# A change to a kernel

A Trainium2 kernel in Tile for eight cores. Each change is traced through the code before it is run; then its result is given, and at the end why.

## The reference

~~~python
import math
import jax, jax.numpy as jnp
from jax import lax
import numpy as np
D_MODEL = 1024
BATCH = 1
SEQ = 1024
DEPTH = 1
CHUNK = 64
N_META = 16
N_HEADS = 8
HEAD_DIM = 64
V_HEAD_DIM = 2 * HEAD_DIM
ATT_QK = N_HEADS * 2 * HEAD_DIM
ATT_V = N_HEADS * V_HEAD_DIM
CONV_CH = D_MODEL
CONV_K = 31
D_FF = 2816
FFN_CONV_K = 3
QB = 128
NEG_INF = -1e30
IN_COLS = 2 * ATT_QK + ATT_V + 2 * CONV_CH + 2 * D_MODEL
kernel_name = "hybrid_diffattn_conformer_conv_stream_block"
def _rms(x, w, eps=1e-6):
    xf = x.astype(jnp.float32)
    y = xf * lax.rsqrt(jnp.mean(xf * xf, axis=-1, keepdims=True) + eps)
    return (y * w.astype(jnp.float32)).astype(x.dtype)
def _layernorm(x, w, b, eps=1e-5):
    xf = x.astype(jnp.float32)
    mu = jnp.mean(xf, axis=-1, keepdims=True)
    xc = xf - mu
    y = xc * lax.rsqrt(jnp.mean(xc * xc, axis=-1, keepdims=True) + eps)
    return (y * w.astype(jnp.float32) + b.astype(jnp.float32)).astype(x.dtype)
def _causal_dwconv(x, w, b):
    k, c = w.shape
    y = lax.conv_general_dilated(
        x, w[:, None, :].astype(x.dtype), window_strides=(1,), padding=[(k - 1, 0)],
        dimension_numbers=('NWC', 'WIO', 'NWC'), feature_group_count=c)
    return y + b.astype(x.dtype)
def _diff_attention(q, k, v, lam, cid):
    b, lp = q.shape[0], q.shape[1]
    nblk = lp // QB
    qf = q.astype(jnp.float32) * (HEAD_DIM ** -0.5)
    kf = k.astype(jnp.float32)
    vf = v.astype(jnp.float32)
    def block(i):
        start = i * QB
        qb = lax.dynamic_slice_in_dim(qf, start, QB, axis=1)
        qc = lax.dynamic_slice_in_dim(cid, start, QB, axis=0)
        s = jnp.einsum('bqhmd,bkhmd->bhmqk', qb, kf)
        mask = cid[None, :] <= qc[:, None]
        p = jax.nn.softmax(jnp.where(mask, s, NEG_INF), axis=-1)
        a = p[:, :, 0] - lam * p[:, :, 1]
        return jnp.einsum('bhqk,bkhe->bqhe', a, vf)
    o = lax.map(block, jnp.arange(nblk))
    return jnp.moveaxis(o, 0, 1).reshape(b, lp, N_HEADS, V_HEAD_DIM)
def setup_float32(seed: int = 0) -> dict:
    key = jax.random.key(0)
    ks = jax.random.split(key, 24)
    f32 = jnp.float32
    nrm = lambda k, shape, scale: (jax.random.normal(k, shape, f32) * scale)
    gain = lambda k, shape: 1.0 + 0.05 * jax.random.normal(k, shape, f32)
    L = DEPTH
    return {
        "x": nrm(ks[0], (BATCH, SEQ, D_MODEL), 1.0),
        "meta_tokens": nrm(ks[1], (N_META, D_MODEL), 0.5),
        "norm_mix_w": gain(ks[2], (L, D_MODEL)),
        "w_in": nrm(ks[3], (L, D_MODEL, IN_COLS), D_MODEL ** -0.5),
        "lambda_q1": nrm(ks[4], (L, HEAD_DIM), 0.1),
        "lambda_k1": nrm(ks[5], (L, HEAD_DIM), 0.1),
        "lambda_q2": nrm(ks[6], (L, HEAD_DIM), 0.1),
        "lambda_k2": nrm(ks[7], (L, HEAD_DIM), 0.1),
        "subln_w": gain(ks[8], (L, V_HEAD_DIM)),
        "conv_dw_w": nrm(ks[9], (L, CONV_K, CONV_CH), CONV_K ** -0.5),
        "conv_dw_b": nrm(ks[10], (L, CONV_CH), 0.02),
        "conv_ln_w": gain(ks[11], (L, CONV_CH)),
        "conv_ln_b": nrm(ks[12], (L, CONV_CH), 0.02),
        "w_conv_out": nrm(ks[13], (L, CONV_CH, D_MODEL), CONV_CH ** -0.5),
        "w_out": nrm(ks[14], (L, D_MODEL, D_MODEL), D_MODEL ** -0.5),
        "norm_ffn_w": gain(ks[15], (L, D_MODEL)),
        "w_up": nrm(ks[16], (L, D_MODEL, 2 * D_FF), D_MODEL ** -0.5),
        "ffn_dw_w": nrm(ks[17], (L, FFN_CONV_K, 2 * D_FF), FFN_CONV_K ** -0.5),
        "ffn_dw_b": nrm(ks[18], (L, 2 * D_FF), 0.02),
        "w_down": nrm(ks[19], (L, D_FF, D_MODEL), D_FF ** -0.5),
        "norm_final_w": gain(ks[20], (D_MODEL,)),
    }
def reference_float32(x, meta_tokens, norm_mix_w, w_in, lambda_q1, lambda_k1, lambda_q2, lambda_k2,
              subln_w, conv_dw_w, conv_dw_b, conv_ln_w, conv_ln_b, w_conv_out, w_out,
              norm_ffn_w, w_up, ffn_dw_w, ffn_dw_b, w_down, norm_final_w):
    b, s, d = x.shape
    total = s + N_META
    lp = ((total + QB - 1) // QB) * QB
    meta = jnp.broadcast_to(meta_tokens[None].astype(x.dtype), (b, N_META, d))
    h = jnp.concatenate([meta, x], axis=1)
    h = jnp.pad(h, ((0, 0), (0, lp - total), (0, 0)))
    pos = jnp.arange(lp)
    cid = jnp.where(pos < N_META, 0, (pos - N_META) // CHUNK + 1)
    splits = [ATT_QK, 2 * ATT_QK, 2 * ATT_QK + ATT_V,
              2 * ATT_QK + ATT_V + 2 * CONV_CH, 2 * ATT_QK + ATT_V + 2 * CONV_CH + D_MODEL]
    for l in range(DEPTH):
        lambda_init = 0.8 - 0.6 * math.exp(-0.3 * l)
        n = _rms(h, norm_mix_w[l])
        z = n @ w_in[l]
        q, k, v, glu, g_att, g_conv = jnp.split(z, splits, axis=-1)
        lam = (jnp.exp(jnp.sum(lambda_q1[l].astype(jnp.float32) * lambda_k1[l].astype(jnp.float32)))
               - jnp.exp(jnp.sum(lambda_q2[l].astype(jnp.float32) * lambda_k2[l].astype(jnp.float32)))
               + lambda_init)
        q = q.reshape(b, lp, N_HEADS, 2, HEAD_DIM)
        k = k.reshape(b, lp, N_HEADS, 2, HEAD_DIM)
        v = v.reshape(b, lp, N_HEADS, V_HEAD_DIM)
        o = _diff_attention(q, k, v, lam, cid)
        y_att = (_rms(o, subln_w[l]) * (1.0 - lambda_init)).reshape(b, lp, ATT_V).astype(h.dtype)
        u = glu[..., :CONV_CH] * jax.nn.sigmoid(glu[..., CONV_CH:])
        u = _causal_dwconv(u, conv_dw_w[l], conv_dw_b[l])
        u = jax.nn.silu(_layernorm(u, conv_ln_w[l], conv_ln_b[l]))
        y_conv = u @ w_conv_out[l]
        m = jax.nn.sigmoid(g_att) * y_att + jax.nn.sigmoid(g_conv) * y_conv
        h = h + m @ w_out[l]
        n2 = _rms(h, norm_ffn_w[l])
        up = _causal_dwconv(n2 @ w_up[l], ffn_dw_w[l], ffn_dw_b[l])
        gate, val = jnp.split(up, 2, axis=-1)
        h = h + (jax.nn.silu(gate) * val) @ w_down[l]
    out = _rms(h, norm_final_w)
    return out[:, N_META:N_META + s]
_drawn_inputs = setup_float32
def setup_float32(seed=0):
    import zlib
    import numpy as np
    out = dict(_drawn_inputs(seed))
    spreads = {}
    factors = {'lambda_k1': 4.194,
     'lambda_q2': 4.465,
     'conv_dw_b': 4.839,
     'conv_ln_w': 2.966,
     'conv_ln_b': 8.0,
     'ffn_dw_b': 4.263,
     'subln_w': 3.628,
     'norm_ffn_w': 2.941}
    for name, (base, spread) in spreads.items():
        noise = np.random.default_rng([zlib.crc32(name.encode()), seed]).standard_normal(out[name].shape)
        drawn = base * np.exp(spread * noise) if base else spread * noise
        out[name] = __import__('jax').numpy.asarray(drawn.astype(out[name].dtype))
    for name, factor in factors.items():
        out[name] = (out[name] * factor).astype(out[name].dtype)
    return out
def setup_inputs():
    return {k: jnp.asarray(v).astype(jnp.bfloat16) for k, v in setup_float32(0).items()}
def reference(**inputs):
    out = reference_float32(**{k: v.astype(jnp.float32) for k, v in inputs.items()})
    return jax.tree.map(lambda v: v.astype(jnp.bfloat16), out)
~~~

## The kernel

This version passes the check below. Lines that stand in the diff are not repeated here, as marked.

~~~python
import concourse.bass as bass
import concourse.tile as tile
from concourse import mybir
from concourse.masks import make_identity
BF = mybir.dt.bfloat16
F32 = mybir.dt.float32
ACT = mybir.ActivationFunctionType
ALU = mybir.AluOpType
AX = mybir.AxisListType
GROUPS = [list(range(8))]
NP = 1040
CHUNKS = [(0, 400), (400, 784), (784, 1040)]
SEC = {"q": 0, "k": 1, "v": 2, "ga": 3, "gb": 4, "gatt": 5, "gconv": 6}
def input_shard_spec():
    ax = ("core_a", "core_b", "hbm")
    return {
        "conv_dw_w": (None, None, ax),
        "conv_dw_b": (None, ax),
    }
def kernel(tc, ins, outs):
    nc = tc.nc
    V, S, G, T, SY = nc.vector, nc.scalar, nc.gpsimd, nc.tensor, nc.sync
    x = ins["x"]
    out = outs[0]
    pid = SY.partition_id()
    from contextlib import ExitStack
    with ExitStack() as es:
        arena = es.enter_context(tc.tile_pool(name="arena", bufs=1))
        const = es.enter_context(tc.tile_pool(name="const", bufs=1))
        work = es.enter_context(tc.tile_pool(name="work", bufs=1))
        small = es.enter_context(tc.tile_pool(name="small", bufs=4))
        att_es = ExitStack()
        dram = es.enter_context(tc.tile_pool(name="dram", bufs=1, space=bass.MemoryType.DRAM))
        rot = att_es.enter_context(tc.tile_pool(name="rot", bufs=2))
# ... lines 35 to 53 stand in the diff
        V.memset(mhalf[:], -0.5)
        def rpow(o, i, eps):
            n = o.shape[0]
            G.tensor_single_scalar(o, i, eps, ALU.add)
            G.tensor_tensor(o, o, mhalf[:n], ALU.pow)
        xt = []
        xm = rot.tile([16, 1024], BF, name="xm", tag="xn")
        SY.dma_start(xm[:], ins["meta_tokens"][:, :])
        vec1 = const.tile([128, 128], BF, name="vec1")
        vec2 = const.tile([128, 128], BF, name="vec2")
        V.memset(vec1[:], 0.0)
        V.memset(vec2[:], 0.0)
        def rows(name, n):
# ... lines 67 to 147 stand in the diff
        V.tensor_single_scalar(lnh[:], VC1[:, 8:24], 0.5, ALU.mult)
        subw = const.tile([128, 1], F32, name="subw")
        V.tensor_single_scalar(subw[:], VC1[:, 77:78], 0.8, ALU.mult)
        wffn = VC1[:, 24:32]
        bff = VC1[:, 32:76]
        cb = VC1[:, 76:77]
        fw = [VC1[:, 80:124], VC2[:, 0:44], VC2[:, 44:88]]
        lp = const.tile([128, 2, 64], F32, name="lp")
        V.tensor_tensor(lp[:], lam4[:, 0::2, :], lam4[:, 1::2, :], ALU.mult)
        ls = const.tile([128, 2], F32, name="ls")
        V.tensor_reduce(ls[:], lp[:], AX.X, ALU.add)
        le = const.tile([128, 2], F32, name="le")
        S.activation(le[:], ls[:], ACT.Exp)
# ... lines 161 to 167 stand in the diff
            T.transpose(pc[:, g, :], cwg[:, g].rearrange("s r c -> s (r c)"), ident[0:8, 0:8])
        V.tensor_single_scalar(cw4[:], pc[:], 0.5, ALU.mult)
        m32 = const.tile([128, 32], BF, name="m32")
        V.tensor_copy(m32[0:32], ident[0:32, 0:32])
        for r in range(1, 4):
            V.tensor_copy(m32[32 * r:32 * r + 32], ident[32 * r:32 * r + 32, 32 * r:32 * r + 32])
# ... lines 174 to 200 stand in the diff
            s0 = (lo - 16) // 128
            n = (t1 - lo) // 128
# ... lines 203 to 283 stand in the diff
        for m in range(2):
            G.memset(maskq[64 * m:64 * m + 1, 0:64], -1e30)
        G.memset(maskk[:], 1.0)
        P = []
        for m in range(2):
            for a in range(2):
                t = att.tile([128, 1152], BF, name=f"P{m}{a}")
                G.memset(t[:], 0.0)
                P.append(t)
        def attend(i):
            if i < 0:
                nq, q0, nk = 16, 0, 0
            else:
                nq, q0, nk = 128, 16 + 128 * i, 128 * (i + 1)
            n = nk + 16
# ... lines 299 to 305 stand in the diff
            pieces = []
            for k0 in range(0, nk, 512):
                pieces.append((k0, min(512, nk - k0)))
            for (k0, kn) in pieces:
                for m in range(2):
                    mm = slice(64 * m, 64 * m + 64)
                    last = k0 + kn == nk
                    T.matmul(sps[m][:nq, k0:k0 + kn], qT[mm, q0:q0 + nq], kT[mm, 16 + k0:16 + k0 + kn],
                             start=True, stop=not last, skip_group_check=True)
            for m in range(2):
                mm = slice(64 * m, 64 * m + 64)
                if nk:
                    T.matmul(sps[m][:nq, nk - 64:nk], maskq[mm, :], maskk[mm, :], start=False, stop=True,
                             skip_group_check=True)
                dst = mt[m][:nq, :] if split else sps[m][:nq, nk:nk + 16]
                T.matmul(dst, qT[mm, q0:q0 + nq], kT[mm, 0:16], start=True, stop=True, skip_group_check=True)
            for m in range(2):
                Pm = P[2 * m + buf]
                nn = nk if split else n
                V.tensor_reduce(nmx[:nq, m:m + 1], sps[m][:nq, 0:nn], AX.X, ALU.max, negate=True)
            if split:
                nm2 = small.tile([128, 2], F32, name="nm2")
                for m in range(2):
                    V.tensor_reduce(nm2[:nq, m:m + 1], mt[m][:nq], AX.X, ALU.max, negate=True)
                V.tensor_tensor(nmx[:nq], nmx[:nq], nm2[:nq], ALU.min)
                l3 = small.tile([128, 2], F32, name="l3")
            for m in range(2):
                Pm = P[2 * m + buf]
                nn = nk if split else n
                S.activation(Pm[:nq, 0:nn], sps[m][:nq, 0:nn], ACT.Exp, bias=nmx[:nq, m:m + 1],
                             accum_out=l2[:nq, m:m + 1])
                if split:
                    S.activation(Pm[:nq, nk:nk + 16], mt[m][:nq, :], ACT.Exp, bias=nmx[:nq, m:m + 1],
                                 accum_out=l3[:nq, m:m + 1])
            if split:
                V.tensor_tensor(l2[:nq], l2[:nq], l3[:nq], ALU.add)
            V.reciprocal(rl[:nq], l2[:nq])
            D0 = rot.tile([128, 128], BF, name="D0")
            D1 = rot.tile([128, 128], BF, name="D1")
            V.tensor_scalar(D0[:nq, :nq], ident[:nq, :nq], rl[:nq, 0:1], None, ALU.mult)
# ... lines 346 to 360 stand in the diff
            osq = rot.tile([128, 128], F32, name="osq")
            oss = small.tile([128, 1], F32, name="oss")
            S.activation(osq[:nq], po[:nq, :], ACT.Square, scale=128 ** -0.5, accum_out=oss[:nq])
            ors = small.tile([128, 1], F32, name="ors")
# ... lines 365 to 438 stand in the diff
        att_es.close()
        rot = es.enter_context(tc.tile_pool(name="ffn", bufs=2, reuse_waits="tile"))
        wd_src = ins["w_down"][0].rearrange("(i p) c -> p i c", p=128)
        wd = []
        for b in range(11):
            off = 122880 + 4096 * b if b < 3 else 4096 * (b - 3)
            t = arena.tile([128, 2, 1024], BF, name=f"wd{b}", offset=off)
            wd.append(t)
            SY.dma_start(t[:], wd_src[:, 2 * b:2 * b + 2, :])
        wf = const.tile([128, 1024], BF, name="wf")
        SY.dma_start(wf[:], ins["norm_final_w"][:].unsqueeze(0).to_broadcast([128, 1024]))
        with tc.tile_pool(name="pa", bufs=1, space=bass.MemoryType.PSUM) as pa, \
                tc.tile_pool(name="pu", bufs=6, space=bass.MemoryType.PSUM) as pu:
            acc = pa.tile([128, 1024], F32, name="acc")
            for i in range(22):
                b, o = i // 2, 128 * (i % 2)
                p = pu.tile([128, 2, 130], F32, name="up")
                res = []
                for h in range(2):
                    for k in range(8):
                        T.matmul(p[:, h, :], wu[b, h][:, k, o:o + 128], n2[:, k, :], start=(k == 0), stop=(k == 7))
                for h in range(2):
                    ci = 22 * h + i
                    g0 = rot.tile([128, 128], F32, name=f"g0{h}")
                    S.activation(g0[:], p[:, h, 2:130], ACT.Identity, bias=bff[:, ci:ci + 1], scale=fw[2][:, ci:ci + 1])
                    g1 = rot.tile([128, 128], F32, name=f"g1{h}")
                    V.scalar_tensor_tensor(g1[:], p[:, h, 1:129], fw[1][:, ci:ci + 1], g0[:], ALU.mult, ALU.add)
                    g2 = rot.tile([128, 128], F32, name=f"g2{h}")
                    V.scalar_tensor_tensor(g2[:], p[:, h, 0:128], fw[0][:, ci:ci + 1], g1[:], ALU.mult, ALU.add)
                    res.append(g2)
                sg = rot.tile([128, 128], F32, name="sg")
                S.activation(sg[:], res[0][:], ACT.Silu)
                aT = rot.tile([128, 128], BF, name="aT")
                G.tensor_tensor(aT[:], sg[:], res[1][:], ALU.mult)
                for h in range(2):
                    T.matmul(acc[:, 512 * h:512 * h + 512], aT[:], wd[i // 2][:, i % 2, 512 * h:512 * h + 512],
                             start=(i == 0), stop=False, skip_group_check=True)
                if i == 1:
                    for j in range(8):
                        T.matmul(acc[:, 128 * j:128 * j + 128], hb[:, j, :], ident[:], start=False, stop=False,
                                 skip_group_check=True)
            fs = rot.tile([128, 1024], BF, name="fs")
            fss = small.tile([128, 1], F32, name="fss")
            S.activation(fs[:], acc[:], ACT.Square, scale=1.0 / 32, accum_out=fss[:])
            frs = small.tile([128, 1], F32, name="frs")
            rpow(frs[:], fss[:], 1e-6)
            fin = work.tile([128, 1024], BF, name="fin", tag="xl")
            V.scalar_tensor_tensor(fin[:], acc[:], frs[:], wf[:], ALU.mult, ALU.mult)
        fall = arena.tile([128, 8, 1024], BF, name="fall", offset=90112)
        with tc.collective(replica_groups=GROUPS, shared_outs=[fall[:]], sems=1) as cc:
            inc = cc.remote_dma_broadcast_einops(fall[:], fin[:], remote_sem=cc.sems[0], repeat="R p f -> S p R f")
            cc.wait_inc(cc.sems[0], inc, acquire=[fall[:]])
        o3 = out[0].rearrange("(r p) f -> p r f", p=128)
        SY.dma_start(o3[:, 0:4], fall[:, 0:4])
        S.dma_start(o3[:, 4:8], fall[:, 4:8])
~~~

## The check

Each version is built for the chip and then run in the instruction-level simulator with its race detector on. The run must end, and the outputs must be finite and agree with the reference within bounds. A version can fail by a data race, a semaphore race, a deadlock, NaN or inf, wrong values, a read of memory that it has not written, or a refusal by the build. The simulator fills memory that was never written with NaN and refuses most reads of bytes that still belong to an earlier tile. Tile gives a tile its slot at its first write; tiles of one tag take their slots in the order in which the code first writes them, while other ready work may be reordered; a deadlock over slots is found when the kernel is built.

## Change 1, to the kernel above

~~~diff
--- before.py
+++ after.py
@@ -35,19 +35,28 @@
         att = att_es.enter_context(tc.tile_pool(name="att", bufs=1))
         psum_es = ExitStack()
         pb = psum_es.enter_context(tc.tile_pool(name="pb", bufs=2, space=bass.MemoryType.PSUM))
-        ps = psum_es.enter_context(tc.tile_pool(name="ps", bufs=4, space=bass.MemoryType.PSUM))
+        pa_ = psum_es.enter_context(tc.tile_pool(name="pa_", bufs=2, space=bass.MemoryType.PSUM))
+        pf_ = psum_es.enter_context(tc.tile_pool(name="pf_", bufs=2, space=bass.MemoryType.PSUM))
+        def psa(shape, dt, name):
+            return pa_.tile(shape, dt, name=name, tag="a")
+        def psf(shape, dt, name):
+            return pf_.tile(shape, dt, name=name, tag="f")
         w_co = arena.tile([128, 8, 1024], BF, name="w_co", offset=0)
         w_o = arena.tile([128, 8, 1024], BF, name="w_o", offset=16384)
         nT = arena.tile([128, 8, NP], BF, name="nT", offset=90112)
         wi = {}
         for n, s in SEC.items():
             wi[n] = arena.tile([128, 8, 128], BF, name=f"wi_{n}", offset=106752 + 2048 * s)
-        XOFF = 121088
+        XOFF = 32768
         U4OFF = 121088
         ident = const.tile([128, 128], BF, name="ident")
         make_identity(nc, ident[:])
         ones_inv = const.tile([128, 128], BF, name="ones_inv")
-        G.memset(ones_inv[:], 1.0 / 1024)
+        V.memset(ones_inv[:], 1.0 / 1024)
+        identf = const.tile([128, 128], F32, name="identf")
+        V.tensor_copy(identf[:], ident[:])
+        onesf = const.tile([128, 128], F32, name="onesf")
+        V.memset(onesf[:], 1.0)
         eps6 = const.tile([128, 1], F32, name="eps6")
         V.memset(eps6[:], 1e-6)
         mhalf = const.tile([128, 1], F32, name="mhalf")
@@ -67,81 +76,104 @@
             a = ins[name]
             a = a[0] if len(a.shape) == 2 else a
             return a.rearrange("(r c) -> r c", c=128)
-        S.dma_start(vec1[0:8, :], rows("norm_mix_w", 8))
         for j in range(8):
-            t = arena.tile([128, 1024], BF, name=f"x{j % 4}", offset=XOFF + 2048 * (j % 4))
-            xt.append(t)
-        def load_x(j, eng):
-            eng.dma_start(xt[j][:], x[0, 128 * j:128 * (j + 1), :])
+            xt.append(arena.tile([128, 1024], BF, name=f"x{j}", offset=XOFF + 2048 * j))
+            (S if j % 2 else SY).dma_start(xt[j][:], x[0, 128 * j:128 * (j + 1), :])
+            if j == 1:
+                S.dma_start(vec1[0:8, :], rows("norm_mix_w", 8))
         def load_wi(n):
             src = ins["w_in"][0].rearrange("(k p) c -> p k c", p=128)
             SY.dma_start(wi[n][:], src[:, :, bass.ds(pid * 128 + SEC[n] * 1024, 128)])
-        load_x(0, SY)
-        load_x(1, S)
-        load_x(2, SY)
-        load_wi("gb")
-        load_x(3, S)
-        load_wi("ga")
-        S.dma_start(vec1[8:16, :], rows("conv_ln_w", 8))
-        S.dma_start(vec1[16:24, :], rows("conv_ln_b", 8))
-        S.dma_start(vec1[24:32, :], rows("norm_ffn_w", 8))
-        S.dma_start(vec1[32:76, :], rows("ffn_dw_b", 44))
-        S.dma_start(vec1[76:77, :], ins["conv_dw_b"][:, :])
-        S.dma_start(vec1[77:78, :], ins["subln_w"][:, :])
-        S.dma_start(vec1[80:124, :], ins["ffn_dw_w"][0, 0].rearrange("(r c) -> r c", c=128))
-        S.dma_start(vec2[0:44, :], ins["ffn_dw_w"][0, 1].rearrange("(r c) -> r c", c=128))
-        S.dma_start(vec2[44:88, :], ins["ffn_dw_w"][0, 2].rearrange("(r c) -> r c", c=128))
+        for n in ["gb", "ga", "k", "q", "v", "gconv", "gatt"]:
+            load_wi(n)
         cw = const.tile([8, 4, 128], BF, name="cw")
         V.memset(cw[:], 0.0)
         wsrc = ins["conv_dw_w"][0]
-        S.dma_start(cw[0:7], wsrc[0:28, :].rearrange("(s r) c -> s r c", r=4))
-        S.dma_start(cw[7:8, 0:3], wsrc[28:31, :].rearrange("(s r) c -> s r c", r=3))
+        SY.dma_start(cw[0:7], wsrc[0:28, :].rearrange("(s r) c -> s r c", r=4))
+        SY.dma_start(cw[7:8, 0:3], wsrc[28:31, :].rearrange("(s r) c -> s r c", r=3))
         lam4 = const.tile([128, 4, 64], BF, name="lam4")
         for q, n in enumerate(["lambda_q1", "lambda_k1", "lambda_q2", "lambda_k2"]):
-            S.dma_start(lam4[:, q, :], ins[n][0:1, :].partition_broadcast(128) if False else ins[n][0:1, :].to_broadcast([128, 64]))
+            SY.dma_start(lam4[:, q, :], ins[n][0:1, :].to_broadcast([128, 64]))
+        SY.dma_start(vec1[8:16, :], rows("conv_ln_w", 8))
+        SY.dma_start(vec1[16:24, :], rows("conv_ln_b", 8))
+        SY.dma_start(vec1[24:32, :], rows("norm_ffn_w", 8))
+        SY.dma_start(vec1[32:76, :], rows("ffn_dw_b", 44))
+        SY.dma_start(vec1[76:77, :], ins["conv_dw_b"][:, :])
+        SY.dma_start(vec1[77:78, :], ins["subln_w"][:, :])
+        SY.dma_start(vec1[80:124, :], ins["ffn_dw_w"][0, 0].rearrange("(r c) -> r c", c=128))
+        SY.dma_start(vec2[0:44, :], ins["ffn_dw_w"][0, 1].rearrange("(r c) -> r c", c=128))
+        last_vec = SY.dma_start(vec2[44:88, :], ins["ffn_dw_w"][0, 2].rearrange("(r c) -> r c", c=128))
         VC1 = const.tile([128, 128], F32, name="VC1")
         VC2 = const.tile([128, 88], F32, name="VC2")
-        def norm_T(xtile, npart, p0, j):
+        wmix = const.tile([128, 8], F32, name="wmix")
+        def norm_T(xtile, n, p0):
             sq = rot.tile([128, 1024], BF, name="sqj", tag="at")
             ss = small.tile([128, 1], F32, name="ss")
-            S.activation(sq[:npart], xtile[:npart], ACT.Square, scale=1.0 / 32, accum_out=ss[:npart])
+            S.activation(sq[:n], xtile[:n], ACT.Square, scale=1.0 / 32, accum_out=ss[:n])
             rs = small.tile([128, 1], F32, name="rs")
-            rpow(rs[:npart], ss[:npart], 1e-6)
-            xn = rot.tile([128, 1024], BF, name="xn")
-            V.tensor_scalar(xn[:npart], xtile[:npart], rs[:npart], None, ALU.mult)
-            pt = ps.tile([128, 8, 128], BF, name="pt", tag="sm")
+            rpow(rs[:n], ss[:n], 1e-6)
+            dg = small.tile([128, 128], BF, name="dg")
+            V.tensor_scalar(dg[:n, :n], ident[:n, :n], rs[:n], None, ALU.mult)
+            pt = pb.tile([128, 8, 128], F32, name="pt", tag="s")
             for k in range(8):
-                T.transpose(pt[:, k, :npart], xn[:npart, 128 * k:128 * (k + 1)], ident[:npart, :npart])
-            dst = nT[:, :, p0:p0 + npart]
-            if j % 2:
-                S.copy(dst, pt[:, :, :npart])
-            else:
-                V.tensor_copy(dst, pt[:, :, :npart])
-        norm_T(xm, 16, 0, 0)
-        pv = ps.tile([128, 128], BF, name="pv", tag="sm")
-        T.transpose(pv[:, 0:32], vec1[0:32, :], ident[0:32, 0:32])
-        V.tensor_copy(VC1[:, 0:32], pv[:, 0:32])
-        w_mix = VC1[:, 0:8]
-        def scale_wi(n, eng):
-            eng.tensor_tensor(wi[n][:], wi[n][:], w_mix.unsqueeze(2).to_broadcast([128, 8, 128]), ALU.mult)
-        for j in range(8):
-            if j < 4:
-                norm_T(xt[j], 128, 16 + 128 * j, j)
-            if j == 1:
-                scale_wi("gb", V)
-                scale_wi("ga", V)
-        for j in range(4, 8):
-            load_x(j, SY if j % 2 == 0 else S)
-        for n in ["gconv", "k", "q", "v", "gatt"]:
-            load_wi(n)
-        for j in range(4, 8):
-            norm_T(xt[j], 128, 16 + 128 * j, j)
-        for n in ["gconv", "k", "q", "v", "gatt"]:
-            scale_wi(n, G)
-        pv1 = ps.tile([128, 128], BF, name="pv1", tag="sm")
+                T.matmul(pt[:, k, :n], xtile[:n, 128 * k:128 * (k + 1)], dg[:n, :n], start=True, stop=True)
+            V.tensor_tensor(nT[:, :, p0:p0 + n], pt[:, :, :n], wmix[:].unsqueeze(2).to_broadcast([128, 8, n]), ALU.mult)
+        pv = psa([128, 8], BF, "pv")
+        T.transpose(pv[:], vec1[0:8, :], ident[0:8, 0:8])
+        V.tensor_copy(wmix[:], pv[:])
+        upad = arena.tile([128, 1072], BF, name="upad", offset=129664)
+        V.memset(upad[:, 0:30], 0.0)
+        V.memset(upad[:, 1070:1072], 0.0)
+        alt = [0]
+        def proj(n, c):
+            t0, t1 = CHUNKS[c]
+            alt[0] += 1
+            p = (psa if alt[0] % 2 else psf)([128, 512], F32, f"pj_{n}{c}")
+            for k in range(8):
+                T.matmul(p[:, 0:t1 - t0], wi[n][:, k, :], nT[:, k, t0:t1], start=(k == 0), stop=(k == 7))
+            return p[:, 0:t1 - t0]
+        def glu(c):
+            t0, t1 = CHUNKS[c]
+            pbb = proj("gb", c)
+            th = rot.tile([128, 400], BF, name="thb")
+            S.activation(th[:, 0:t1 - t0], pbb, ACT.Tanh, scale=0.5)
+            pa = proj("ga", c)
+            V.scalar_tensor_tensor(upad[:, 30 + t0:30 + t1], th[:, 0:t1 - t0], 1.0, pa, ALU.add, ALU.mult)
+        norm_T(xt[0], 128, 16)
+        norm_T(xm, 16, 0)
+        for j in range(1, 8):
+            norm_T(xt[j], 128, 16 + 128 * j)
+            if j in (2, 5, 7):
+                glu({2: 0, 5: 1, 7: 2}[j])
+        U4 = arena.tile([128, 4, 1068], BF, name="U4", offset=U4OFF)
+        last_u4 = None
+        for g in range(4):
+            for r in range(4):
+                o, i = U4[32 * r:32 * r + 32, g, :], upad[32 * g:32 * g + 32, r:r + 1068]
+                if r < 2:
+                    V.tensor_copy(o, i)
+                else:
+                    last_u4 = SY.dma_start(o, i)
+        S1 = work.tile([128, 8, 2, 130], BF, name="S1")
+        S2 = work.tile([128, 8, 130], BF, name="S2")
+        kT = att.tile([128, NP], BF, name="kT")
+        qT = att.tile([128, NP], BF, name="qT")
+        for c, (t0, t1) in enumerate(CHUNKS):
+            V.tensor_copy(kT[:, t0:t1], proj("k", c))
+        for c, (t0, t1) in enumerate(CHUNKS):
+            S.activation(qT[:, t0:t1], proj("q", c), ACT.Copy, scale=0.125)
+        vx = att.tile([128, 9, 128], BF, name="vx")
+        for g, kts in enumerate([[0, 1, 2, 3], [4, 5, 6, 7], [8]]):
+            p = (psa if g % 2 else psf)([128, 4, 128], F32, f"pv_{g}")
+            for a, kt in enumerate(kts):
+                p0 = 16 + 128 * kt if kt < 8 else 0
+                for k in range(8):
+                    T.matmul(p[:, a, :], nT[:, k, p0:p0 + 128], wi["v"][:, k, :], start=(k == 0), stop=(k == 7))
+            V.tensor_copy(vx[:, kts[0]:kts[-1] + 1, :], p[:, 0:len(kts), :])
+        pv1 = psf([128, 128], BF, "pv1")
         T.transpose(pv1[:], vec1[:], ident[:])
-        V.tensor_copy(VC1[:, 32:128], pv1[:, 32:128])
-        pv2 = ps.tile([128, 128], BF, name="pv2", tag="sm")
+        V.tensor_copy(VC1[:], pv1[:])
+        pv2 = psf([128, 128], BF, "pv2")
         T.transpose(pv2[:], vec2[:], ident[:])
         V.tensor_copy(VC2[:], pv2[:, 0:88])
         lnh = const.tile([128, 16], F32, name="lnh")
@@ -161,7 +193,7 @@
         nlam = const.tile([128, 1], F32, name="nlam")
         V.tensor_scalar(nlam[:], le[:, 1:2], le[:, 0:1], -0.2, ALU.subtract, ALU.add)
         cw4 = const.tile([128, 4, 8], F32, name="cw4")
-        pc = ps.tile([128, 4, 8], BF, name="pc", tag="sm")
+        pc = psf([128, 4, 8], BF, "pc")
         cwg = const.tile([8, 4, 4, 32], BF, name="cwg")
         V.tensor_copy(cwg[:], cw[:].rearrange("s r (g c) -> s g r c", g=4))
         for g in range(4):
@@ -174,27 +206,6 @@
         WC = const.tile([128, 32, 32], BF, name="WC")
         G.tensor_tensor(WC[:], m32[:].unsqueeze(1).to_broadcast([128, 32, 32]),
                         cw4[:].rearrange("p g s -> p (g s)").unsqueeze(2).to_broadcast([128, 32, 32]), ALU.mult)
-        def proj(n, c):
-            t0, t1 = CHUNKS[c]
-            p = ps.tile([128, 512], F32, name=f"pj_{n}{c}", tag="sm")
-            for k in range(8):
-                T.matmul(p[:, 0:t1 - t0], wi[n][:, k, :], nT[:, k, t0:t1], start=(k == 0), stop=(k == 7))
-            return p[:, 0:t1 - t0]
-        upad = arena.tile([128, 1072], BF, name="upad", offset=129664)
-        V.memset(upad[:, 0:30], 0.0)
-        V.memset(upad[:, 1070:1072], 0.0)
-        S1 = work.tile([128, 8, 2, 130], BF, name="S1")
-        S2 = work.tile([128, 8, 130], BF, name="S2")
-        for c, (t0, t1) in enumerate(CHUNKS):
-            pbb = proj("gb", c)
-            th = rot.tile([128, 400], BF, name="thb")
-            S.activation(th[:, 0:t1 - t0], pbb, ACT.Tanh, scale=0.5)
-            pa = proj("ga", c)
-            V.scalar_tensor_tensor(upad[:, 30 + t0:30 + t1], th[:, 0:t1 - t0], 1.0, pa, ALU.add, ALU.mult)
-        U4 = arena.tile([128, 4, 1068], BF, name="U4", offset=U4OFF)
-        for g in range(4):
-            for r in range(4):
-                (SY if (g + r) % 2 else S).dma_start(U4[32 * r:32 * r + 32, g, :], upad[32 * g:32 * g + 32, r:r + 1068])
         def windows(dst, c):
             t0, t1 = CHUNKS[c]
             lo = max(t0, 16)
@@ -203,81 +214,6 @@
             return dst[:, s0:s0 + n, 2:130], lo - t0
         def v3(p, off, n):
             return p[:, off:off + 128 * n].rearrange("p (n f) -> p n f", f=128)
-        for c, (t0, t1) in enumerate(CHUNKS):
-            p = proj("gconv", c)
-            dst, off = windows(S1[:, :, 1, :], c)
-            S.activation(dst, v3(p, off, dst.shape[1]), ACT.Tanh, scale=0.5)
-            if c == 0:
-                S.activation(S1[:, 0, 1, 0:2], p[:, 14:16], ACT.Tanh, scale=0.5)
-        V.tensor_copy(S1[:, 1:8, 1, 0:2], S1[:, 0:7, 1, 128:130])
-        kT = att.tile([128, NP], BF, name="kT")
-        qT = att.tile([128, NP], BF, name="qT")
-        for c, (t0, t1) in enumerate(CHUNKS):
-            V.tensor_copy(kT[:, t0:t1], proj("k", c))
-        for c, (t0, t1) in enumerate(CHUNKS):
-            S.activation(qT[:, t0:t1], proj("q", c), ACT.Copy, scale=0.125)
-        for c, (t0, t1) in enumerate(CHUNKS):
-            n = t1 - t0
-            p = ps.tile([128, 512], F32, name=f"cv{c}", tag="sm")
-            for s in range(8):
-                for g in range(4):
-                    T.matmul(p[32 * g:32 * g + 32, 0:n], WC[:, g * 8 + s, :], U4[:, g, t0 + 4 * s:t0 + 4 * s + n],
-                             start=(s == 0), stop=(s == 7), tile_position=(0, 32 * g))
-            dst, off = windows(S1[:, :, 0, :], c)
-            S.activation(dst, v3(p, off, dst.shape[1]), ACT.Identity, bias=cb)
-            if c == 0:
-                S.activation(S1[:, 0, 0, 0:2], p[:, 14:16], ACT.Identity, bias=cb)
-        V.tensor_copy(S1[:, 1:8, 0, 0:2], S1[:, 0:7, 0, 128:130])
-        R1 = work.tile([128, 8, 2, 130], BF, name="R1", tag="R1")
-        with tc.collective(replica_groups=GROUPS, shared_outs=[R1[:]], sems=1) as cc:
-            inc = cc.remote_dma_broadcast_einops(
-                R1[:].rearrange("p r a f -> p r (a f)"), S1[:].rearrange("p r a f -> p r (a f)"),
-                remote_sem=cc.sems[0], rearrange="R p S f -> S p R f")
-            cc.wait_inc(cc.sems[0], inc, acquire=[R1[:]])
-        vx = att.tile([128, 9, 128], BF, name="vx")
-        for g, kts in enumerate([[0, 1, 2, 3], [4, 5, 6, 7], [8]]):
-            p = ps.tile([128, 4, 128], F32, name=f"pv_{g}", tag="sm")
-            for a, kt in enumerate(kts):
-                p0 = 16 + 128 * kt if kt < 8 else 0
-                for k in range(8):
-                    T.matmul(p[:, a, :], nT[:, k, p0:p0 + 128], wi["v"][:, k, :], start=(k == 0), stop=(k == 7))
-            V.tensor_copy(vx[:, kts[0]:kts[-1] + 1, :], p[:, 0:len(kts), :])
-        sa = att.tile([128, NP], BF, name="sa")
-        for c, (t0, t1) in enumerate(CHUNKS):
-            S.activation(sa[:, t0:t1], proj("gatt", c), ACT.Tanh, scale=0.5)
-        V.tensor_single_scalar(sa[:], sa[:], 1.0, ALU.add)
-        SY.dma_start(w_co[:], ins["w_conv_out"][0].rearrange("(k p) c -> p k c", p=128))
-        SY.dma_start(w_o[:], ins["w_out"][0].rearrange("(k p) c -> p k c", p=128))
-        wu_src = ins["w_up"][0].rearrange("(k p) c -> p k c", p=128)
-        wu = {}
-        for b in range(11):
-            for h in range(2):
-                idx = 2 * b + h
-                off = 32768 + 4096 * idx if idx < 14 else 90112 + 4096 * (idx - 14)
-                t = arena.tile([128, 8, 256], BF, name=f"wu{idx}", offset=off)
-                wu[b, h] = t
-        def load_wu(b):
-            for h in range(2):
-                SY.dma_start(wu[b, h][:], wu_src[:, :, 2816 * h + 256 * b:2816 * h + 256 * (b + 1)])
-        for b in range(11):
-            load_wu(b)
-        hh = dram.tile([16, 1024], BF, name="hh")
-        SY.dma_start(hh[0:2, :], ins["meta_tokens"][14:16, :])
-        SY.dma_start(hh[2:16, :].rearrange("(s t) d -> s t d", t=2),
-                     x[0].rearrange("(s t) d -> s t d", t=128)[0:7, 126:128, :])
-        xl = work.tile([128, 1024], BF, name="xl", tag="xl")
-        xh = work.tile([2, 1024], BF, name="xh")
-        SY.dma_start(xl[:], x[0, bass.ds(pid * 128, 128), :])
-        SY.dma_start(xh[:], hh[bass.ds(pid * 2, 2), :])
-        xT = work.tile([128, 8, 130], BF, name="xT")
-        pt = ps.tile([128, 8, 128], BF, name="ptl", tag="sm")
-        for k in range(8):
-            T.transpose(pt[:, k, :], xl[:, 128 * k:128 * (k + 1)], ident[:])
-        S.copy(xT[:, :, 2:130], pt[:])
-        pt2 = ps.tile([128, 8, 2], BF, name="ptl2", tag="sm")
-        for k in range(8):
-            T.transpose(pt2[:, k, :], xh[:, 128 * k:128 * (k + 1)], ident[0:2, 0:2])
-        S.copy(xT[:, :, 0:2], pt2[:])
         maskq = const.tile([128, 128], BF, name="maskq")
         maskk = const.tile([128, 64], BF, name="maskk")
         G.memset(maskq[:], 0.0)
@@ -299,7 +235,7 @@
             buf = i % 2
             split = n > 1024
             sps = [pb.tile([128, 1024], F32, name=f"s{m}", tag="s") for m in range(2)]
-            mt = [ps.tile([128, 16], F32, name=f"smeta{m}", tag="sm") for m in range(2)] if split else None
+            mt = [psa([128, 16], F32, f"smeta{m}") for m in range(2)] if split else None
             nmx = small.tile([128, 2], F32, name="nmx")
             l2 = small.tile([128, 2], F32, name="l2")
             rl = small.tile([128, 2], F32, name="rl")
@@ -346,15 +282,15 @@
             V.tensor_scalar(D1[:nq, :nq], ident[:nq, :nq], rl[:nq, 1:2], nlam[:nq], ALU.mult, ALU.mult)
             nt = (i + 1) + 1
             ATs = rot.tile([128, 9, 128], BF, name="ATs", tag="at")
-            po = ps.tile([128, 128], F32, name="po", tag="sm")
             for g0 in range(0, nt, 4):
                 gn = min(4, nt - g0)
-                pat = ps.tile([128, 4, 128], F32, name="pat", tag="sm")
+                pat = psa([128, 4, 128], F32, "pat")
                 for a in range(gn):
                     kt = g0 + a
                     T.matmul(pat[:, a, :nq], P[buf][:nq, 128 * kt:128 * kt + 128], D0[:nq, :nq], start=True, stop=False)
                     T.matmul(pat[:, a, :nq], P[2 + buf][:nq, 128 * kt:128 * kt + 128], D1[:nq, :nq], start=False, stop=True)
                 (S.copy if (g0 // 4) % 2 else V.tensor_copy)(ATs[:, g0:g0 + gn, :nq], pat[:, 0:gn, :nq])
+            po = psa([128, 128], F32, "po")
             for kt in range(nt):
                 vt = kt if kt < nt - 1 else 8
                 T.matmul(po[:nq, :], ATs[:, kt, :nq], vx[:, vt, :], start=(kt == 0), stop=(kt == nt - 1))
@@ -365,74 +301,168 @@
             rpow(ors[:nq], oss[:nq], 1e-6)
             on = rot.tile([128, 128], BF, name="on")
             V.tensor_scalar(on[:nq], po[:nq, :], ors[:nq], None, ALU.mult)
-            pot = ps.tile([128, 128], BF, name="pot", tag="sm")
+            pot = psa([128, 128], BF, "pot")
             T.transpose(pot[:, :nq], on[:nq, :], ident[:nq, :nq])
             if i < 0:
                 V.scalar_tensor_tensor(S2[:, 0, 0:2], pot[:, 14:16], subw[:], sa[:, 14:16], ALU.mult, ALU.mult)
             else:
                 V.scalar_tensor_tensor(S2[:, i, 2:130], pot[:], subw[:], sa[:, q0:q0 + 128], ALU.mult, ALU.mult)
-        attend(-1)
-        for i in range(8):
+        sa = att.tile([128, NP], BF, name="sa")
+        for c, (t0, t1) in enumerate(CHUNKS):
+            S.activation(sa[:, t0:t1], proj("gatt", c), ACT.Tanh, scale=0.5)
+        V.tensor_single_scalar(sa[:], sa[:], 1.0, ALU.add)
+        attend(7)
+        for c, (t0, t1) in enumerate(CHUNKS):
+            p = proj("gconv", c)
+            dst, off = windows(S1[:, :, 1, :], c)
+            S.activation(dst, v3(p, off, dst.shape[1]), ACT.Tanh, scale=0.5)
+            if c == 0:
+                S.activation(S1[:, 0, 1, 0:2], p[:, 14:16], ACT.Tanh, scale=0.5)
+        V.tensor_copy(S1[:, 1:8, 1, 0:2], S1[:, 0:7, 1, 128:130])
+        for c, (t0, t1) in enumerate(CHUNKS):
+            n = t1 - t0
+            p = psf([128, 512], F32, f"cv{c}")
+            for s in range(8):
+                for g in range(4):
+                    T.matmul(p[32 * g:32 * g + 32, 0:n], WC[:, g * 8 + s, :], U4[:, g, t0 + 4 * s:t0 + 4 * s + n],
+                             start=(s == 0), stop=(s == 7), tile_position=(0, 32 * g))
+            dst, off = windows(S1[:, :, 0, :], c)
+            S.activation(dst, v3(p, off, dst.shape[1]), ACT.Identity, bias=cb)
+            if c == 0:
+                S.activation(S1[:, 0, 0, 0:2], p[:, 14:16], ACT.Identity, bias=cb)
+        V.tensor_copy(S1[:, 1:8, 0, 0:2], S1[:, 0:7, 0, 128:130])
+        R1 = work.tile([128, 8, 2, 130], BF, name="R1", tag="R1")
+        with tc.collective(replica_groups=GROUPS, shared_outs=[R1[:]], sems=1) as cc:
+            inc = cc.remote_dma_broadcast_einops(
+                R1[:].rearrange("p r a f -> p r (a f)"), S1[:].rearrange("p r a f -> p r (a f)"),
+                remote_sem=cc.sems[0], rearrange="R p S f -> S p R f")
+            cc.wait_inc(cc.sems[0], inc, acquire=[R1[:]])
+        w_in_flight = [last_u4, last_vec]
+        def load_w(dst, src):
+            d = SY.dma_start(dst, src)
+            tc.add_manual_dep(d.ins, w_in_flight[-3 if len(w_in_flight) > 2 else 0].ins.name,
+                              mybir.DependencyInfo(mybir.DependencyClass.Sync, mybir.DependencyReason.DATA),
+                              reason="pace")
+            w_in_flight.append(d)
+        for w, n in ((w_co, "w_conv_out"), (w_o, "w_out")):
+            src = ins[n][0].rearrange("(k p) c -> p k c", p=128)
+            for k in range(0, 8, 2):
+                load_w(w[:, k:k + 2, :], src[:, k:k + 2, :])
+        wu_src = ins["w_up"][0].rearrange("(k p) c -> p k c", p=128)
+        wu = {}
+        for b in range(11):
+            for h in range(2):
+                idx = 2 * b + h
+                off = 32768 + 4096 * idx if idx < 14 else 90112 + 4096 * (idx - 14)
+                wu[b, h] = arena.tile([128, 8, 256], BF, name=f"wu{idx}", offset=off)
+        def load_wu(b):
+            for h in range(2):
+                load_w(wu[b, h][:], wu_src[:, :, 2816 * h + 256 * b:2816 * h + 256 * (b + 1)])
+        for b in range(11):
+            load_wu(b)
+        b8 = lambda a: a.unsqueeze(1).to_broadcast([128, 8, 130])
+        def tstat(p, c, src):
+            for o, lo in ((0, 2), (1, 0)):
+                for k in range(8):
+                    T.matmul(p[:, c + o:c + o + 1], src[:, k, lo:lo + 128], ones_inv[:, 0:1], start=(k == 0), stop=(k == 7))
+        def spread(p, col):
+            L = work.tile([128, 128], F32, name="L")
+            V.tensor_scalar(L[:], onesf[:], col[:, 0:1], None, ALU.mult)
+            L2 = work.tile([2, 128], F32, name="L2")
+            V.tensor_scalar(L2[:], onesf[0:2, :], col[0:2, 1:2], None, ALU.mult)
+            T.matmul(p[:, 2:130], L[:], identf[:], start=True, stop=True)
+            T.matmul(p[:, 0:2], L2[:], identf[0:2, 0:2], start=True, stop=True)
+        def ln_branch():
+            usq = work.tile([128, 8, 130], BF, name="usq", tag="usq")
+            S.activation(usq[:], R1[:, :, 0, :], ACT.Square)
+            pst = psf([128, 4], F32, "pst")
+            tstat(pst, 0, R1[:, :, 0, :])
+            tstat(pst, 2, usq)
+            st = work.tile([128, 4], F32, name="st")
+            V.tensor_copy(st[:], pst[:])
+            var = work.tile([128, 2], F32, name="var")
+            V.tensor_tensor(var[:], st[:, 0:2], st[:, 0:2], ALU.mult)
+            V.tensor_tensor(var[:], st[:, 2:4], var[:], ALU.subtract)
+            V.tensor_scalar(var[:], var[:], 0.0, 1e-5, ALU.max, ALU.add)
+            for a in range(2):
+                G.tensor_tensor(var[:, a:a + 1], var[:, a:a + 1], mhalf[:], ALU.pow)
+            V.tensor_tensor(st[:, 0:2], st[:, 0:2], var[:], ALU.mult)
+            pr = psf([128, 2, 130], F32, "pr")
+            spread(pr[:, 0, :], var)
+            spread(pr[:, 1, :], st)
+            z = work.tile([128, 8, 130], F32, name="z", tag="z")
+            V.tensor_tensor(z[:], R1[:, :, 0, :], b8(pr[:, 0, :]), ALU.mult)
+            V.tensor_tensor(z[:], z[:], b8(pr[:, 1, :]), ALU.subtract)
+            thz = work.tile([128, 8, 130], BF, name="thz", tag="thz")
+            for k in range(8):
+                V.tensor_scalar(z[:, k, :], z[:, k, :], lnh[:, k:k + 1], lnh[:, 8 + k:9 + k], ALU.mult, ALU.add)
+            S.activation(thz[:], z[:], ACT.Tanh)
+            V.scalar_tensor_tensor(usq[:], thz[:], 1.0, z[:], ALU.add, ALU.mult)
+            return usq
+        m2 = work.tile([128, 8, 130], BF, name="m2", tag="m2")
+        def dmajor(w, rhs, post):
+            for n, j0 in enumerate((0, 3, 6)):
+                jn = min(3, 8 - j0)
+                p = psf([128, 3, 130], F32, "dm")
+                for a in range(jn):
+                    for k in range(8):
+                        T.matmul(p[:, a, :], w[:, k, 128 * (j0 + a):128 * (j0 + a + 1)], rhs[:, k, :],
+                                 start=(k == 0), stop=(k == 7))
+                post(j0, jn, p[:, 0:jn, :])
+        def conv_out():
+            zz = ln_branch()
+            dmajor(w_co, zz, lambda j, n, p: V.scalar_tensor_tensor(
+                m2[:, j:j + n, :], R1[:, j:j + n, 1, :], 1.0, p, ALU.add, ALU.mult))
+        attend(6)
+        attend(5)
+        attend(4)
+        conv_out()
+        for i in (3, 2, 1, 0, -1):
             attend(i)
+        hh = dram.tile([16, 1024], BF, name="hh")
+        G.dma_start(hh[0:2, :], ins["meta_tokens"][14:16, :])
+        G.dma_start(hh[2:16, :].rearrange("(s t) d -> s t d", t=2),
+                    x[0].rearrange("(s t) d -> s t d", t=128)[0:7, 126:128, :])
+        xl = work.tile([128, 1024], BF, name="xl", tag="xl")
+        xh = work.tile([2, 1024], BF, name="xh")
+        SY.dma_start(xl[:], x[0, bass.ds(pid * 128, 128), :])
+        SY.dma_start(xh[:], hh[bass.ds(pid * 2, 2), :])
+        xT = work.tile([128, 8, 130], BF, name="xT")
+        pt = psf([128, 8, 128], BF, "ptl")
+        for k in range(8):
+            T.transpose(pt[:, k, :], xl[:, 128 * k:128 * (k + 1)], ident[:])
+        S.copy(xT[:, :, 2:130], pt[:])
+        pt2 = psf([128, 8, 2], BF, "ptl2")
+        for k in range(8):
+            T.transpose(pt2[:, k, :], xh[:, 128 * k:128 * (k + 1)], ident[0:2, 0:2])
+        S.copy(xT[:, :, 0:2], pt2[:])
         V.tensor_copy(S2[:, 1:8, 0:2], S2[:, 0:7, 128:130])
         R2 = work.tile([128, 8, 130], BF, name="R2")
         with tc.collective(replica_groups=GROUPS, shared_outs=[R2[:]], sems=1) as cc:
             inc = cc.remote_dma_broadcast_einops(R2[:], S2[:], remote_sem=cc.sems[0], rearrange="R p S f -> S p R f")
             cc.wait_inc(cc.sems[0], inc, acquire=[R2[:]])
-        usq = work.tile([128, 8, 130], BF, name="usq", tag="usq")
-        G.tensor_tensor(usq[:], R1[:, :, 0, :], R1[:, :, 0, :], ALU.mult)
-        pst = ps.tile([128, 2, 130], F32, name="pst", tag="sm")
-        for k in range(8):
-            T.matmul(pst[:, 0, :], ones_inv[:], R1[:, k, 0, :], start=(k == 0), stop=(k == 7))
-        for k in range(8):
-            T.matmul(pst[:, 1, :], ones_inv[:], usq[:, k, :], start=(k == 0), stop=(k == 7))
-        mu = work.tile([128, 130], F32, name="mu")
-        V.tensor_copy(mu[:], pst[:, 0, :])
-        var = work.tile([128, 130], F32, name="var")
-        V.tensor_tensor(var[:], mu[:], mu[:], ALU.mult)
-        V.tensor_tensor(var[:], pst[:, 1, :], var[:], ALU.subtract)
-        V.tensor_scalar(var[:], var[:], 0.0, 1e-5, ALU.max, ALU.add)
-        S.activation(var[:], var[:], ACT.Ln)
-        S.activation(var[:], var[:], ACT.Exp, scale=-0.5)
-        z = work.tile([128, 8, 130], F32, name="z", tag="z")
-        b8 = lambda a: a.unsqueeze(1).to_broadcast([128, 8, 130])
-        G.tensor_tensor(z[:], R1[:, :, 0, :], b8(mu[:]), ALU.subtract)
-        G.tensor_tensor(z[:], z[:], b8(var[:]), ALU.mult)
-        for k in range(8):
-            G.tensor_scalar(z[:, k, :], z[:, k, :], lnh[:, k:k + 1], lnh[:, 8 + k:9 + k], ALU.mult, ALU.add)
-        thz = work.tile([128, 8, 130], BF, name="thz", tag="thz")
-        S.activation(thz[:], z[:], ACT.Tanh)
-        V.scalar_tensor_tensor(usq[:], thz[:], 1.0, z[:], ALU.add, ALU.mult)
-        m2 = work.tile([128, 8, 130], BF, name="m2", tag="m2")
-        def dmajor(w, rhs, post):
-            for j0 in (0, 3, 6):
-                jn = min(3, 8 - j0)
-                p = ps.tile([128, 3, 130], F32, name="dm", tag="sm")
-                for a in range(jn):
-                    for k in range(8):
-                        T.matmul(p[:, a, :], w[:, k, 128 * (j0 + a):128 * (j0 + a + 1)], rhs[:, k, :],
-                                 start=(k == 0), stop=(k == 7))
-                post(j0, jn, p[:, 0:jn, :])
-        dmajor(w_co, usq, lambda j, n, p: V.scalar_tensor_tensor(
-            m2[:, j:j + n, :], R1[:, j:j + n, 1, :], 1.0, p, ALU.add, ALU.mult))
         mT = work.tile([128, 8, 130], BF, name="mT")
         V.tensor_tensor(mT[:], m2[:], R2[:], ALU.add)
         h2 = work.tile([128, 8, 130], F32, name="h2", tag="z")
         hsq = work.tile([128, 8, 130], BF, name="hsq", tag="usq")
+        hw = work.tile([128, 8, 130], F32, name="hw", tag="R1")
         def post_o(j, n, p):
             V.scalar_tensor_tensor(h2[:, j:j + n, :], p, 0.5, xT[:, j:j + n, :], ALU.mult, ALU.add)
             S.activation(hsq[:, j:j + n, :], h2[:, j:j + n, :], ACT.Square)
+            V.tensor_tensor(hw[:, j:j + n, :], h2[:, j:j + n, :], wffn[:, j:j + n].unsqueeze(2).to_broadcast([128, n, 130]),
+                            ALU.mult)
         dmajor(w_o, mT, post_o)
-        pms = ps.tile([128, 130], F32, name="pms", tag="sm")
-        for k in range(8):
-            T.matmul(pms[:], ones_inv[:], hsq[:, k, :], start=(k == 0), stop=(k == 7))
-        hw = work.tile([128, 8, 130], F32, name="hw", tag="R1")
-        G.tensor_tensor(hw[:], h2[:], wffn.unsqueeze(2).to_broadcast([128, 8, 130]), ALU.mult)
-        r2 = work.tile([128, 130], F32, name="r2")
-        S.activation(r2[:], pms[:], ACT.Ln, bias=eps6[:])
-        S.activation(r2[:], r2[:], ACT.Exp, scale=-0.5)
+        pms = psf([128, 2], F32, "pms")
+        tstat(pms, 0, hsq)
+        r2 = work.tile([128, 2], F32, name="r2")
+        V.tensor_single_scalar(r2[:], pms[:], 1e-6, ALU.add)
+        for a in range(2):
+            G.tensor_tensor(r2[:, a:a + 1], r2[:, a:a + 1], mhalf[:], ALU.pow)
+        pr2 = psf([128, 130], F32, "pr2")
+        spread(pr2, r2)
         n2 = work.tile([128, 8, 130], BF, name="n2", tag="thz")
-        V.tensor_tensor(n2[:], hw[:], b8(r2[:]), ALU.mult)
+        for k in (0, 4):
+            V.tensor_tensor(n2[:, k:k + 4, :], hw[:, k:k + 4, :], pr2[:].unsqueeze(1).to_broadcast([128, 4, 130]), ALU.mult)
         hb = work.tile([128, 8, 128], BF, name="hb", tag="m2")
         S.copy(hb[:], h2[:, :, 2:130])
         psum_es.close()
~~~

### Trace

1. The diff, hunk by hunk.
 - Hunk 1: PSUM pool `ps` (4 slots) becomes `pa_` (2, tag "a") and `pf_` (2, tag "f"); `XOFF` moves to 32768; `identf` and `onesf` are added.
 - Hunk 2: eight `x` tiles; `norm_T` by a matmul with `diag(rs)`; `wmix` on `nT` instead of on `wi`; projections of gb/ga, k, q and v move up; half of `U4` comes from vector copies.
 - Hunk 3: `pc` goes to `psf`.
 - Hunk 4: the old `proj`, `upad` and `U4` blocks go.
 - Hunk 5: the old conv, collective, `vx`, `sa`, weight-load and `xT` blocks go.
 - Hunks 6 and 7: `mt`, `pat`, `po` from tag "a", with `po` taken after `pat`.
 - Hunk 8: `attend` runs 7, 6, 5, 4, then 3, 2, 1, 0, -1; paced `load_w`; new `ln_branch`, `tstat`, `spread`; new FFN norm.

2. PSUM banks. `pb` holds 2 slots of `[128, 1024]` F32, 4096 bytes each, so 4 banks; `pa_` and `pf_` hold 2 each. The total is 8 banks. The largest "a"/"f" tiles are `pat` (4 x 128 x 4 = 2048 bytes) and `ptl` (8 x 128 x 2 = 2048). This fits exactly.

3. SBUF in bytes.
 - Arena ends at `wd2`: 122880 + 8192 + 4096 = 135168.
 - `const`, with small tiles padded to 32: 10944.
 - `work`, with `L`, `L2`, `st`, `var`, `r2`: 32256.
 - `small`, four slots of 608 including `dg`: 2432.
 - `rot`, two of 6432: 12864.
 - `att`: 6240 + 2304 + 9216 = 17760.
 The sum is 211424. The Trainium skill's SBUF page gives about 208 KiB usable. It fits with about 1,400 to spare.

4. Arena overlaps. `x0`..`x7` take 32768..49152, later `wu0`..`wu3`; `nT` and `wi` (90112..121088) and the head of `U4` later become `wu14`..`wu21`. The last readers of `nT` and `U4` are `proj("gconv", 2)` and the `cv2` matmuls, both traced before `load_w`. No weight load therefore has to wait for work placed behind it.

5. `norm_T`. `T.matmul(pt[:, k, :n], xtile[:n, ...], dg[:n, :n], start=True, stop=True)` yields x.T times diag(rs). Four k share a bank, but each group closes in one matmul; clearing bits does not clear data. Coverage: after j=2 columns reach 16 + 384 = 400, after j=5 784, after j=7 1040, matching `CHUNKS`; `norm_T(xm, 16, 0)` precedes the first `glu`. `wmix` is written before the first `norm_T`. The bf16 rounding of `rs` costs a fraction of a percent.

6. `U4`. For r=3 the source runs 3..1071 of 1072, all written: 0:30 and 1070:1072 by memset, 30:1070 by `glu`. The copies for r=0,1 shift whole quadrants, with one SBUF input each, so the two-input quadrant hazard does not arise.

7. Slots. In `attend(7)`, n = 1040, so `split` holds and the two `mt` tiles take both "a" slots. Their last reads are the Exp activations; the `pat` matmuls need those results anyway, so no cycle forms. `po` then follows the `pat` tiles and `pot` uses the other slot. Tag "f" never needs more than two tiles at once: `pst` is copied to `st` before `pr`.

8. Pacing. The first `load_w` depends on `last_u4`, the second on `last_u4`, the third on `last_vec`, the fourth on the first load. Every edge points back. `xl` is traced behind the loads on the same queue, which at most delays it.

9. `tstat` and `spread`. Column 0 holds tokens 2..129; column 1 holds tokens 0..127, of which rows 0:2 are used. `spread` gives p[c, 2+t] = col[t, 0] and p[c, j] = col[j, 1]. The mean times rstd is subtracted after the rstd product, which is the same layer norm. Each vector operation has one PSUM input. The `pow` on gpsimd touches SBUF only. `hw` (tag "R1") is written once `conv_out` has finished with `R1`.

10. The reversed order of `attend`: does it depend on state kept between calls? The `P` tiles are zeroed once: `G.memset(t[:], 0.0)`. Call i writes `Pm[:nq, 0:nn]`, which is columns 0..128(i+1)+16 in all. The transposing matmuls read `P[buf][:nq, 128 * kt:128 * kt + 128]` for kt up to nt-1 = i+1, so columns 0..128(i+2). Each call reads 112 columns past what it wrote.
 - In the old order -1, 0, 1, ..., 7, the earlier user of a buffer is i-2, which wrote fewer columns, so the 112 are still zero.

11. New order by hand.
 - i=7, buf 1: writes 0..1040, reads 0..1152; the tail is zero.
 - i=6, buf 0: writes 0..912, reads 0..1024; the tail is zero.
 - i=5, buf 1: n = 784, reads 0..896. Columns 784..896 hold the exponentials of `attend(7)`.
 - i=0, buf 0: writes 0..144, reads 0..256; 144..256 hold values from `attend(2)`.
 - i=-1, buf 1: writes 0..16, reads 0..128; 16..128 hold values from `attend(1)`.

12. Do the stale columns meet zeros on the other side? The last tile uses `vt = ... 8`, and `vx[:, 8, :]` is built with `p0 = 0` from `nT[:, k, 0:128]`: rows 16..127 are the real v of tokens 16..127. The matmul `T.matmul(po[:nq, :], ATs[:, kt, :nq], vx[:, vt, :], ...)` contracts all 128 rows. No memset or row limit exists in `attend`. So 112 extra keys enter `po`, scaled by this block's `rl`, while `l2` does not count them. The bytes belong to the same live `P` tile and are finite, so no read is refused.

13. Size. For i=5 about 112 foreign weights join 784; for i=0 112 join 144; for i=-1 112 join 16. The RMS that follows normalises length, not direction, and `subln_w` is scaled by 3.628. Blocks 5 down to -1 all carry it, on every schedule, into `S2`, `R2`, `mT` and the output.

14. Weighing. Space, banks, slots and the new norms close. The one fault is certain: the descending order breaks the zero tail of `P`. Forecast: the kernel builds and runs to the end with finite outputs that differ from the reference well beyond rounding.

Verdict before the run: it gives wrong values (chance of passing: 4 in 100).

### Result

The version gave wrong values.

~~~text
AssertionError: relative error 3.807068e-01 > 2e-2
assert 0.3807068253026541 < 0.02
~~~

## Trying a fix

Steps 11 and 12 already found the fault behind relative error 0.3807 against the 0.02 bound: the descending `attend` calls leave a stale tail in `P`. Zeroing rows 16..127 of `vx[:, 8, :]` makes those 112 weights harmless in any order, so the new order stays.

~~~diff
--- before.py
+++ after.py
@@ -164,4 +164,5 @@
             S.activation(qT[:, t0:t1], proj("q", c), ACT.Copy, scale=0.125)
         vx = att.tile([128, 9, 128], BF, name="vx")
+        V.memset(vx[:, 8, :], 0.0)
         for g, kts in enumerate([[0, 1, 2, 3], [4, 5, 6, 7], [8]]):
             p = (psa if g % 2 else psf)([128, 4, 128], F32, f"pv_{g}")
@@ -170,5 +171,6 @@
                 for k in range(8):
                     T.matmul(p[:, a, :], nT[:, k, p0:p0 + 128], wi["v"][:, k, :], start=(k == 0), stop=(k == 7))
-            V.tensor_copy(vx[:, kts[0]:kts[-1] + 1, :], p[:, 0:len(kts), :])
+            vr = 16 if kts[0] == 8 else 128
+            V.tensor_copy(vx[:vr, kts[0]:kts[-1] + 1, :], p[:vr, 0:len(kts), :])
         pv1 = psf([128, 128], BF, "pv1")
         T.transpose(pv1[:], vec1[:], ident[:])
~~~

Only rows 0..15 of the ninth value tile remain nonzero, and they pair with the 16 meta columns each call writes. Stale columns hold zeros or exponentials of at most 1, so their products with zero stay zero. The patch adds one memset from partition 0 and no bytes or slots. The remaining risk is a second numerical slip, in the rewritten layer norm or the bf16 `dg` scaling, that the large error hid; both recompute correctly by hand. Chance of passing: 90 in 100.

The patched version passed the check.

The pass confirms that, with the ninth value tile zero below its meta rows, no other fault pushes the error over the bound in the simulator; the patched version was not run on a chip. The patch cures the fault: `P` keeps its stale tail, but every weight there now meets a zero. It keeps the whole change and gives up nothing but one extra memset on `vx`. The memset and the row-limited copy were tested only together.

## Why change 1 failed

The rule comes from the code: a column of `P` that a call reads past the `n = nk + 16` it writes may reach `po` only if its weight, or the row of `vx[:, 8, :]` that it meets, is zero. Before the change the weight was zero: `attend(-1)`, then `for i in range(8)`, meant that the buffer's earlier user `i - 2` always wrote fewer columns, so the one `G.memset(t[:], 0.0)` still held there. A chip would compute the same wrong sum (not run).

The trace in hindsight. The forecast was right, by the real cause. Steps 10 to 12 decided it, and they hold: the columns read past those written, the descending calls, and the nonzero rows of `vx[:, 8, :]`. The space sum of step 3, 211424 bytes of about 208 KiB, and the pacing indices of step 8 hold as well. The patched version keeps the descending calls, the banks, the pacing, `spread` and `tstat` as they are, so its pass bears out in the simulator that the parts which steps 2 to 9 cleared hold no fault that fails the check. Nothing deciding rested on left-out lines.

To carry over. When a change reorders calls that share a buffer zeroed only once, compare the columns each call reads with those it writes, and check whether any earlier user of that buffer, in the new order, wrote in the columns that are read but not rewritten. If one did, what it left there must meet zeros, be cleared or stay outside the rows that the matmul contracts.
